# A change to a kernel

A Trainium2 kernel in Tile. Each change is traced through the code before it is run; then its result is given, and at the end why.

## The inputs

From the reference program:

~~~python
D_MODEL = 1024
BATCH = 1
SEQ = 2048
DEPTH = 1
DEC_BATCH = 1
DEC_SEQ = 32
PAST_LEN = 1024
CHUNK = 64
BAND_CHUNKS = 8
ATT_WINDOW = BAND_CHUNKS * CHUNK
A_HEADS = 8
A_HEAD_DIM = D_MODEL // 16
A_WIDTH = A_HEADS * A_HEAD_DIM
REL_MAX = 128
N_REL = (CHUNK - 1) + REL_MAX + 1
B_HEADS = 8
B_HEAD_DIM = D_MODEL // 16
B_WIDTH = B_HEADS * B_HEAD_DIM
B_QKV = 3 * B_WIDTH
CONV_W = 4
GDN_CHUNK = 64
SPLIT_SIZES = (A_WIDTH, A_WIDTH, A_WIDTH, A_WIDTH, B_QKV, B_WIDTH, B_HEADS, B_HEADS, D_MODEL, D_MODEL)
IN_DIM = 4 * A_WIDTH + B_QKV + B_WIDTH + 2 * B_HEADS + 2 * D_MODEL
ALPHA = (2 * DEPTH) ** 0.25
BETA = (8 * DEPTH) ** -0.25
LN_EPS = 1e-5
NORM_EPS = 1e-6
kernel_name = 'hybrid_chunkband_gdn_streaming_step'
~~~

The reference program's inputs, by name, type and shape:

~~~text
x_prompt: float32 [1, 2048, 1024]
x_sample: float32 [1, 32, 1024]
cache_attn_k: float32 [1, 1, 512, 8, 64]
cache_attn_v: float32 [1, 1, 512, 8, 64]
state_conv: float32 [1, 1, 3, 1536]
state_gdn: float32 [1, 1, 8, 64, 64]
ln0_g: float32 [1024]
ln0_b: float32 [1024]
w_in: float32 [1, 1024, 6160]
rel_bias: float32 [1, 8, 192]
conv_w: float32 [1, 4, 1536]
a_log: float32 [1, 8]
dt_bias: float32 [1, 8]
gdn_norm_w: float32 [1, 64]
w_branch_a: float32 [1, 512, 1024]
w_branch_b: float32 [1, 512, 1024]
w_out: float32 [1, 1024, 1024]
ln_g: float32 [1, 1024]
ln_b: float32 [1, 1024]
~~~

## The kernel

This version passes the check below. Parts that the changes do not touch are left out, as marked.

~~~python
import heapq
import math
from collections import deque
from contextlib import ExitStack
import concourse.bass as bass
import concourse.tile as tile
from concourse import mybir
from concourse._compat import with_exitstack
from concourse.masks import make_identity
F32 = mybir.dt.float32
F32R = mybir.dt.float32r
F16 = mybir.dt.float16
# ... lines 13 to 16 left out
PSUM = bass.MemoryType.PSUM
DRAM = bass.MemoryType.DRAM
P = 128
D = 1024
KD = D // P
SEQ = 2048
DEC = 32
T = SEQ + DEC
HALF = SEQ // 2
NH = 8
NP = NH // 2
HD = 64
CH = 64
BAND = 512
KEYS = BAND + P
NREL = 192
# ... lines 33 to 42 left out
NPAR, NSIDE = 4, 3
# ... lines 44 to 49 left out
for _p in range(1, NP):
    ORDER += [(_p, 0), (_p, 1), (_p, 2), (_p - 1, 3)] + [None] * FILL[_p]
ORDER += [(NP - 1, 3)]
# ... lines 53 to 62 left out
AB_BLOCKS = [[(0, 512, 0), (512, 512, 0)], [(0, 512, 0), (512, 512, 0), (HALF, DEC, 0)]]
HCOLS = [HALF, HALF + DEC]
HS = (slice(0, HD), slice(HD, P))
class Stream:
    def __init__(self, gen, clock):
        self.gen, self.clock, self.last = gen, clock, None
class Gate:
    def __init__(self, flow, n):
        self.flow, self.free, self.queue = flow, [0.0] * n, deque()
    def ask(self, s):
# ... lines 73 to 75 left out
        else:
            self.queue.append(s)
    def give(self):
        t = self.flow.cur.clock
        if self.queue:
            s = self.queue.popleft()
            s.clock = max(s.clock, t)
# ... lines 83 to 88 stand in the diff
    def ask(self, s):
        if self.at is None:
            self.queue.append(s)
        else:
            s.clock = max(s.clock, self.at)
            self.flow.push(s)
    def done(self):
        self.at = self.flow.cur.clock
# ... lines 97 to 100 left out
class Queue:
    def __init__(self, flow):
        self.items, self.count = deque(), Gate(flow, 0)
    def put(self, x):
        self.items.append(x)
        self.count.give()
    def get(self):
        yield self.count
        return self.items.popleft()
class Flow:
    def __init__(self):
        self.heap, self.n, self.busy = [], 0, {}
        self.cur = Stream(None, 0.0)
# ... lines 114 to 116 left out
    def start(self, gen, at=None):
        self.push(Stream(gen, self.cur.clock if at is None else at))
    def run(self, until=None):
        outer = self.cur
        while self.heap and (until is None or until.at is None):
            s = heapq.heappop(self.heap)[2]
            self.cur = s
# ... lines 124 to 127 left out
            if what is None:
# ... lines 129 to 134 left out
        outer.clock = max(outer.clock, self.cur.clock)
        self.cur = outer
        assert until is None or until.at is not None, "a stream waits for good"
    def spend(self, key, cost):
        s = self.cur
        if key == "PE":
            t = s.clock if s.last == key else s.clock + HOP_PE
        else:
            t = s.clock + (HOP_SAME if s.last == key else HOP)
        t = max(t, self.busy.get(key, 0.0)) + cost
        self.busy[key] = s.clock = t
        s.last = key
    def transfer(self, queue, size):
        start = max(self.cur.clock + 0.2, self.busy.get(queue, 0.0)) + 0.5
# ... lines 149 to 157 left out
class Engine:
    def __init__(self, flow, eng, key):
        self.flow, self.eng, self.key, self.table = flow, eng, key, False
    def price(self, name, a, k):
# ... lines 162 to 173 left out
        far = any(getattr(x, "space", None) == PSUM for x in ins + [out])
# ... lines 175 to 178 left out
        more = sum(not isinstance(k.get(x, 0.0), (int, float, type(None)))
                   for x in ("scale", "bias", "accum_out", "scalar1", "scalar2"))
        if self.key == "S":
# ... lines 182 to 185 left out
            return (0.05 if far else 0.093) + 0.093 * more + n / 1200.0
        fast = name in ("tensor_copy", "tensor_scalar") and not far
        return (0.125 if far else 0.068) + 0.06 * more * fast + n / (1920.0 if fast else 960.0)
# ... lines 189 to 197 left out
def trunk(ctx: ExitStack, tc: tile.TileContext, x_p, x_s, cache_k, cache_v, st_conv, st_gdn,
# ... lines 199 to 201 left out
    ctx.enter_context(tc.manual_schedule())
    flow = Flow()
    V = Engine(flow, nc.vector, "V")
    S = Engine(flow, nc.scalar, "S")
    G = Engine(flow, nc.gpsimd, "G")
    PE = Engine(flow, nc.tensor, "PE")
    nc.scalar.preload_act_table_set("exp_and_others")
    def dma(dst, src, eng=nc.sync):
        eng.dma_start(dst, src)
        n = 4
        for k in dst.shape:
            n *= k
        n = max(n, n // (4 * dst.shape[-1]) * 768)
# ... lines 215 to 229 stand in the diff
    gc_dram = dram.tile([NH, GCOLS], F32, name="gc_dram")
    ext_row = dram.tile([NH, 768], F32, name="ext_row")
    ext_dram = [dram.tile([P, 768], F32, name=f"ext_dram{h}") for h in range(NH)]
    kst_dram = [dram.tile([P, 2, BAND], F16, name=f"kst_d{p}") for p in range(NP)]
    v_dram = [dram.tile([P, BAND], F32, name=f"v_d{p}") for p in range(NP)]
# ... lines 235 to 243 left out
    state = const.tile([P, NP, HD], F32, name="state")
    state_s = const.tile([P, NP, HD], F32, name="state_s")
# ... lines 246 to 260 left out
    def power(out, sums):
        yield bank["b"]
        ps = pt("b")
        PE.matmul(ps[:, 0:1], tiny[:], sums, start=True, stop=True)
        yield
        V.tensor_scalar(out=out, in0=ps[:, 0:1], scalar1=1e-24, scalar2=None, op0=ALU.add)
# ... lines 267 to 270 left out
        V.tensor_scalar(out=out.bitcast(I32), in0=out.bitcast(I32), scalar1=0x7F800000, scalar2=None,
                        op0=ALU.bitwise_and)
    def norm_params(sp):
# ... lines 274 to 277 left out
        ps = pt("b")
# ... lines 279 to 284 left out
        V.scalar_tensor_tensor(out=top[:, 0], in0=ln0gT[:], scalar=-1.0, in1=ln0gT[:], op0=ALU.mult, op1=ALU.max)
        V.scalar_tensor_tensor(out=top[:, 1], in0=ln0bT[:], scalar=-1.0, in1=ln0bT[:], op0=ALU.mult, op1=ALU.max)
        V.scalar_tensor_tensor(out=top[:, 0], in0=top[:, 0], scalar=D ** 0.5, in1=top[:, 1], op0=ALU.mult, op1=ALU.add)
        V.tensor_tensor(out=top[:, 1], in0=top[:, 0], in1=top[:, 0], op=ALU.mult)
        V.tensor_reduce(out=h_scale[:, 0:1], in_=top[:, 1], axis=AX.X, op=ALU.add)
        yield
        yield from power(h_scale[:, 1:2], h_scale[:, 0:1])
        V.reciprocal(out=h_scale[:, 2:3], in_=h_scale[:, 1:2])
        V.tensor_scalar(out=ln0gT[:], in0=ln0gT[:], scalar1=h_scale[:, 1:2], scalar2=None, op0=ALU.mult)
        V.tensor_scalar(out=ln0bT[:], in0=ln0bT[:], scalar1=h_scale[:, 1:2], scalar2=None, op0=ALU.mult)
        scaled.done()
    def setup(sp):
# ... lines 297 to 304 left out
        for p in range(NP):
# ... lines 306 to 317 left out
        ps = pt("b")
# ... lines 319 to 322 left out
        V.tensor_scalar(out=gnw[:], in0=ps[:, 84:85], scalar1=0.5, scalar2=None, op0=ALU.mult)
        bank["b"].give()
        yield
        S.activation(out=nalog[:], in_=alog[:], func=AF.Exp)
        V.tensor_scalar(out=nalog[:], in0=nalog[:], scalar1=-1.0, scalar2=None, op0=ALU.mult)
    def setup2(sp):
        rr = sp.tile([NH, NREL], F32, name="rr")
        yield dma(rr[:], rel_rev)
# ... lines 331 to 350 left out
    def build_h(half, xpool, nx):
# ... lines 352 to 363 left out
        def one(b, t, rows):
# ... lines 365 to 370 left out
            st = xpool.tile([P, 2, 6], F32, tag="st", bufs=nx, name=f"st{gt}")
# ... lines 372 to 384 left out
            todo = [2, 2, 2]
# ... lines 386 to 444 left out
    class Job:
        def __init__(self, half, wid, src, evac=None, key=None, cols=P, blocks=None):
            self.wid = wid
            self.half, self.src, self.evac, self.cols, self.key, self.slots = half, src, evac, cols, key, ()
            self.end = self.two = False
            self.blocks = blocks or BLOCKS[half]
# ... lines 451 to 477 left out
        for _ in range(NRAW):
            yield raw_gate
        front_w.done()
    def divide():
        while True:
# ... lines 483 to 486 left out
            sc = w_scale[:, job.wid:job.wid + 1]
# ... lines 488 to 508 left out
    def multiply():
        while True:
            some, todo = [], [(0, 0)]
            while todo:
                bi, which = todo.pop(0)
                if which == len(some):
                    some.append((yield from q_w.get()))
                    job = some[which][0]
                    if which == 0:
                        todo = [(b, w) for b in range(len(job.blocks)) for w in range(1 + job.two)][1:]
# ... lines 519 to 524 left out
                job, wh, wl = some[which]
                c0, n, gcol = job.blocks[bi]
# ... lines 527 to 530 left out
                yield bank["pj"]
                ps = pt("pj")
# ... lines 533 to 540 left out
                for k in range(KD):
                    PE.matmul(ps[:, 0:n], wh[:, k], hl[:, k, :], start=False, stop=(k == KD - 1))
                    if k == KD - 1:
                        last = bi == len(job.blocks) - 1
                        if job.end and (bi == 0 or last):
                            h_free[0 if bi == 0 else 1].give()
                        if last:
# ... lines 548 to 550 left out
                if job.end and job.half == 1:
                    if last:
# ... lines 553 to 557 left out
    w_ready = {(br, k, c): mark() for br in range(2) for k in range(NP) for c in range(2)}
    w_ready.update({("o", k, c): mark() for k in range(KD) for c in range(2)})
    def split(hi, lo, wr, give, eng, t, m):
        yield t
        S.copy(out=hi, in_=wr)
# ... lines 563 to 567 left out
    def split_w(br, k, c, wr, t, give=None):
# ... lines 569 to 571 left out
    def claim_w(br):
# ... lines 573 to 579 left out
        ts = [pool.tile([P, NP, 512], F32R, tag=n, bufs=1, name=f"w{n}{br}") for n in names]
        wres[br] = [ts[0::2], ts[1::2]]
        claimed[br].done()
    def leave():
        for _ in range(2):
# ... lines 585 to 587 left out
    def carries():
        for src, dst in ((carry, nc_p), (carry_s, nc_s)):
            for q in range(3):
# ... lines 591 to 593 left out
                ps = pt("b")
# ... lines 595 to 602 left out
    def job_gate(half, br, f):
        def evac(bi, c0, n, gcol, ps):
# ... lines 605 to 607 left out
            bank["pj"].give()
            yield
            yield dma(sig_dram[br][f][:, gcol:gcol + n], t[:, 0:n])
            sig_slots.give()
        wid = 32 + 8 * br + f
        return Job(half, wid, [(0, w_in[wid])], evac)
# ... lines 614 to 619 stand in the diff
        done = mark()
        def chunked(ap):
            return ap.rearrange("p (c i) -> p c i", i=CH)
# ... lines 623 to 628 left out
        def diag(name, bufs):
            ts = []
            for i in range(bufs):
                t = bp.tile([P, 8, P], F32, name=f"{name}{i}")
                V.memset(t[:], 0.0)
                ts.append(t)
# ... lines 635 to 642 stand in the diff
        class Block:
            pass
        def block(p, b):
# ... lines 646 to 648 left out
            k.prep, k.side = mark(), mark()
            if p is None:
                k.nch = NP
                k.gcol, k.beta = col[:, 0, :, nch_all - 1], col[:, 1, :, nch_all - 1]
                k.negc = negc[:, :, nch_all - 1]
                k.state = [state_s[:, q, :] for q in range(NP)]
            else:
# ... lines 656 to 658 left out
                k.negc = negc[:, p, cs]
                k.state = [state[:, p, :]] * 8
            return k
        blocks = [[block(p, b) for b in range(2)] for p in range(NP)]
        sample = block(None, 0) if last else None
        order = [k for pair in blocks for k in pair]
        if last:
            order.append(sample)
            sample.qk = bp.tile([P, 2, NP * CH], F32, name="qk_s")
            sample.v = bp.tile([P, NP * CH], F32, name="v_s")
            sample.z = bp.tile([P, NP, DEC], F32, name="z_s")
            G.memset(sample.qk[:], 0.0)
            G.memset(sample.v[:], 0.0)
# ... lines 672 to 679 stand in the diff
            def decay(bi, c0, n):
                w = max(n, CH)
                ab = raw[:, c0:c0 + w] if bi < 2 else raw_s[:, 0:w]
                t1 = bp.tile([P, 512], F32, tag="ex", bufs=1, name="row1")[0:NH]
                t2 = bp.tile([P, 8, HD], F32, tag="e_in", bufs=1, name="row2")[0:NH].rearrange("p c i -> p (c i)")
                yield tail_slot
# ... lines 686 to 692 left out
                V.tensor_scalar(out=be, in0=be, scalar1=0.5, scalar2=0.5, op0=ALU.mult, op1=ALU.add)
# ... lines 694 to 698 left out
                V.scalar_tensor_tensor(out=t2[:, 0:n], in0=a, scalar=0.0, in1=t1[:, 0:n], op0=ALU.max, op1=ALU.add)
                V.tensor_scalar(out=t2[:, 0:n], in0=t2[:, 0:n], scalar1=nalog[:], scalar2=None, op0=ALU.mult)
                V.tensor_tensor_scan(out=ab[0:NH, 0:w], data0=reset[:, 0:w], data1=t2[:, 0:w], initial=0.0,
                                     op0=ALU.mult, op1=ALU.add)
                tail_slot.give()
# ... lines 704 to 707 left out
                cps = pt("b")[:, 0:nb * 40].rearrange("p (c r) -> p c r", r=40)
# ... lines 709 to 719 left out
                nv = negc[:, :, cb:cb + nb]
# ... lines 721 to 725 left out
            def evac(bi, c0, n, gcol, ps):
                nonlocal raw, raw_s
                if bi == 0:
                    raw = bp.tile([P, 32, 32], F32, tag="sys_p", bufs=2, name="ab")[:].rearrange("p j i -> p (j i)")
                    G.memset(raw[0:40, 0:HALF], 0.0)
                    if last:
# ... lines 732 to 737 left out
                V.scalar_tensor_tensor(out=ab[0:40], in0=ps[0:40, 0:n], scalar=inv[0:40], in1=ab[0:40], op0=ALU.mult,
                                       op1=ALU.add)
                bank["pj"].give()
                yield
                V.tensor_scalar(out=ab[0:NH], in0=ab[0:NH], scalar1=dtb[:], scalar2=None, op0=ALU.add)
                S.activation(out=ab[32:40], in_=ab[32:40], func=AF.Tanh, scale=0.5)
                yield
                decays.put(lambda: decay(bi, c0, n))
            return evac, ()
        def conv(raw, f, n, out):
# ... lines 748 to 750 left out
            for t in range(1, 4):
                V.scalar_tensor_tensor(out=acc[:, 0:n], in0=raw[:, t:t + n], scalar=cwT[:, f, t:t + 1],
                                       in1=acc[:, 0:n], op0=ALU.mult, op1=ALU.add)
# ... lines 754 to 757 left out
            V.scalar_tensor_tensor(out=out, in0=e[:, 0:n], scalar=1.0, in1=acc[:, 0:n], op0=ALU.add, op1=ALU.mult)
            yield
        def worker(todo):
            while True:
                f = yield from todo.get()
                yield from f()
        def job_conv(p, i):
            f = 4 * i + p
            raw = raw_s = None
            def begin():
# ... lines 768 to 770 left out
                if last:
                    raw_s = bp.tile([P, 3 + DEC], F32, tag="raw_s", bufs=2, name=f"raws{p}{i}")
                    G.tensor_copy(raw_s[:, 0:3], carry_s[:, f, :])
            def finish(b):
                k = blocks[p][b]
# ... lines 776 to 784 left out
                if b == 1:
                    G.tensor_copy(carry[:, f, :], raw[:, HALF:HALF + 3])
                    if last:
                        G.tensor_copy(carry_s[:, f, :], raw_s[:, DEC:DEC + 3])
                        cs = slice(p * CH, p * CH + DEC)
                        yield from conv(raw_s, f, DEC, sample.qk[:, i, cs] if i < 2 else sample.v[:, cs])
                        if p == NP - 1 and i:
                            (sample.qk_ready if i == 1 else sample.v_ready).done()
                    raw_slots.give()
            def evac(bi, c0, n, gcol, ps):
# ... lines 795 to 801 left out
                bank["pj"].give()
                yield
                if bi == 0:
                    todo.put(lambda: finish(0))
                elif bi == len(BLOCKS[half]) - 1:
                    todo.put(lambda: finish(1))
            return evac, (raw_slots,)
        def job_z(p):
            def evac(bi, c0, n, gcol, ps):
# ... lines 811 to 815 left out
                V.scalar_tensor_tensor(out=t[:, 0:m], in0=t[:, 0:m], scalar=1.0, in1=ps[:, 0:m],
                                       op0=ALU.add, op1=ALU.mult)
                if m < n:
                    V.scalar_tensor_tensor(out=sample.z[:, p, :], in0=t[:, m:n], scalar=1.0, in1=ps[:, m:n],
                                           op0=ALU.add, op1=ALU.mult)
                bank["pj"].give()
# ... lines 822 to 824 left out
                if bi == 0:
                    blocks[p][0].z_ready.done()
                elif bi == len(BLOCKS[half]) - 1:
                    blocks[p][1].z_ready.done()
                    if last and p == NP - 1:
                        sample.z_ready.done()
            return evac, ()
        def prep():
            yield decay_done
            for k in order:
                yield e_slot
                nch = k.nch
                n = nch * CH
                gcb = k.gcb = bp.tile([P, 512], F32, tag="gcb", bufs=1, name="gcb")
                g0 = half * HALF
                for h in range(2):
                    if k.p is None:
                        src = gc_dram[:].rearrange("(p h) t -> h p t", h=2)[h:h + 1, :, SEQ:SEQ + CH]
                        t = dma(chunked(gcb[HS[h], 0:n]), src.to_broadcast([HD, NP, CH]))
                    else:
                        c0 = g0 + k.b * 512
                        t = dma(gcb[HS[h], 0:n], gc_dram[2 * k.p + h:2 * k.p + h + 1, c0:c0 + n].to_broadcast([HD, n]))
                yield t
                e_in = k.e_in = bp.tile([P, 8, HD], F32, tag="e_in", bufs=1, name="e_in")
                V.tensor_tensor(out=e_in[:, 0:nch], in0=chunked(gcb[:, 0:n]), in1=bcast(k.gcol, nch), op=ALU.subtract)
                yield
                for h in range(2):
                    G.affine_select(out=hv(e_in, h)[:, 0:nch], in_=hv(e_in, h)[:, 0:nch],
                                    pattern=[[0, nch], [1, HD]], base=0, channel_multiplier=-1,
                                    compare_op=ALU.is_ge, fill=NEG)
# ... lines 855 to 861 stand in the diff
                S.activation(out=ex[:, 0:n], in_=gcb[:, 0:n], func=AF.Exp)
                S.activation(out=s_k, in_=s_k, func=AF.Exp)
                yield
                V.tensor_copy(s_l, chunked(ex[:, 0:n])[:, :, CH - 1])
                k.prep.done()
        def lengths(k, i, ss, ps, sq):
# ... lines 868 to 874 left out
            for h in range(2):
                V.tensor_scalar(out=hv(ss, h)[:, i, 0:nch], in0=sv[:, 0:nch, h], scalar1=0.25, scalar2=NORM_EPS,
                                op0=ALU.mult, op1=ALU.add)
# ... lines 878 to 881 left out
        def by_token(src, nch, put):
            m = nch // 2
            yield bank["b"]
            ps = pt("b")
# ... lines 886 to 893 left out
            bank["b"].give()
            yield
        def side(k, ss):
# ... lines 897 to 904 stand in the diff
                yield
            e_slot.give()
            swap = bp.tile([P, 2, 8], F32, tag="low", bufs=3, name="swap")
            for h in range(2):
                S.copy(out=swap[HS[1 - h], :, 0:nch], in_=k.sc[HS[h], 0:3:2, 0:nch])
            yield
            def scale(i, o, h):
                x = k.sc[HS[h], 2 * i, o:nch:2] if o == h else swap[HS[o], i, o:nch:2]
                return x.unsqueeze(2).to_broadcast([HD, nch // 2, HD])
            def put_k(o, h, v):
                V.tensor_tensor(out=k.kdb[HS[h], o:nch:2, HS[h]], in0=v, in1=scale(1, o, h), op=ALU.mult)
            def put_v(o, h, v):
                x = scale(0, o, h)
                if k.p is None:
                    V.tensor_tensor(out=k.v_t[HS[h], o:nch:2], in0=v, in1=x, op=ALU.mult)
                else:
# ... lines 921 to 928 stand in the diff
            bank["b"].give()
            if k.p is not None:
                qk_slots.give()
            G.tensor_tensor(out=k.rr[:, 0:nch], in0=ss[:, 0, 0:nch], in1=expo[:, 0, 0:nch], op=ALU.pow)
            yield k.v_ready
            yield from by_token(k.v, nch, put_v)
            if k.p is not None:
                v_slots.give()
            k.side.done()
        def local():
            for k in order:
                yield from system(k)
# ... lines 941 to 958 stand in the diff
            bank["b"].give()
            inv = bp.tile([P, 8], F32, tag="inv", bufs=2, name="inv")
            V.reciprocal(out=inv[:, 0:nch], in_=ss[:, 1, 0:nch])
# ... lines 962 to 965 left out
            for g0 in range(0, nch, 4):
                g1 = min(nch, g0 + 4)
                yield bank["b"]
                ps = pt("b")
                for c in range(g0, g1):
                    PE.matmul(ps[:, (c - g0) * P:(c - g0 + 1) * P], kb[:, c, :], qk[:, :, c * CH:(c + 1) * CH],
# ... lines 972 to 974 left out
                V.tensor_tensor(out=p_c[:, g0:g1], in0=pv[:, :, 1, :], in1=e_p[:, g0:g1], op=ALU.mult)
                yield
                for h in range(2):
                    V.tensor_tensor(out=qkb[HS[h], g0:g1, HS[h]], in0=hv(pv, h)[:, :, 0, :],
# ... lines 979 to 985 stand in the diff
            q_sys.put((k, t))
            flow.start(side(k, ss))
        def solve():
            while True:
                k, t = yield from q_sys.get()
                sys_p = bp.tile([P, 32, 32], F32, tag="sys_p", bufs=2, name="sys_p")
                sys_u = bp.tile([P, 8, 32], F32, tag="sys_u", bufs=2, name="sys_u")
                sys_t = bp.tile([P, 8, 32], F32, tag="sys_t", bufs=2, name="sys_t")
                G.memset(sys_u[:], 0.0)
# ... lines 995 to 1006 stand in the diff
                nr = j // 4 + 1
                w = 31 - j
                if nr == 1:
                    V.tensor_scalar(out=sys_t[:, 0, 0:w], in0=sys_p[:, j, j + 1:32], scalar1=sys_u[:, 0, j:j + 1],
                                    scalar2=None, op0=ALU.mult)
                else:
                    V.tensor_tensor(out=sys_t[:, 0:nr, 0:w], in0=sys_u[:, 0:nr, j:j + 1].to_broadcast([P, nr, w]),
                                    in1=sys_p[:, j:j + 1, j + 1:32].to_broadcast([P, nr, w]), op=ALU.mult)
                V.tensor_tensor(out=sys_u[:, 0:nr, j + 1:32], in0=sys_u[:, 0:nr, j + 1:32],
# ... lines 1016 to 1025 stand in the diff
            yield t
            tu_t = bp.tile([P, 8, 32], F32, tag="tu_t", bufs=1, name="tu_t")
            V.transpose(out=tu_t[:, 0:nch], in_=tu[:, 0:nch])
            for h in range(2):
                for b in range(2):
                    r0 = h * HD + b * 32
                    S.copy(out=ub[r0:r0 + 32, 0:nch, r0:r0 + 32], in_=tu[r0:r0 + 32, 0:nch])
# ... lines 1033 to 1035 left out
            for h in range(2):
                r0 = h * HD
                yield bank["ba"[h]]
                ps = pt("ba"[h])
                banks_.append(ps)
                for c in range(nch):
                    PE.matmul(ps[r0 + 32:r0 + 64, c * 32:(c + 1) * 32], p_c[r0:r0 + 32, c, 32:64], tu_t[r0:r0 + 32, c, :],
# ... lines 1043 to 1053 left out
                              tu[r0:r0 + 32, c, :], start=True, stop=True)
            yield
            for h in range(2):
                r0 = h * HD
# ... lines 1058 to 1104 stand in the diff
            n = nch * CH
            yield tail_slot
            sq = bp.tile([P, 512], F32, tag="po", bufs=2, name="sqo")
            S.activation(out=chunked(sq[:, 0:n]), in_=k.v_t[:, 0:nch], func=AF.Square)
# ... lines 1109 to 1111 left out
            V.tensor_reduce(out=m0, in_=chunked(sq[:, 0:n]), axis=AX.X, op=ALU.add)
            lens = k.rr[:, 0:nch]
            if k.p is not None:
# ... lines 1115 to 1120 left out
            V.tensor_scalar(out=m0, in0=m0, scalar1=1.0 / HD, scalar2=NORM_EPS, op0=ALU.mult, op1=ALU.add)
# ... lines 1122 to 1126 left out
            G.tensor_tensor(out=k.v_t[:, 0:nch], in0=k.v_t[:, 0:nch], in1=bcast(m2, nch), op=ALU.mult)
# ... lines 1128 to 1130 left out
            if k.p is None:
                gb = bp.tile([P, NP, DEC], F32, tag="gs", bufs=1, name="gs")
                for h in range(2):
                    yield bank["a"]
                    ps = pt("a")
                    for c in range(nch):
                        PE.matmul(ps[HS[h], c * CH:(c + 1) * CH], k.v_t[HS[h], c, :], ident[HS[h], HS[h]],
# ... lines 1138 to 1141 left out
                    for q in range(NP):
# ... lines 1143 to 1145 left out
            else:
# ... lines 1147 to 1151 left out
                ps = pt("a")
                for c in range(4):
                    PE.transpose(ps[:, c * P:(c + 1) * P], k.v_t[:, 2 * c:2 * c + 2, :].rearrange("p c d -> p (c d)"), ident[:])
# ... lines 1155 to 1160 left out
                                           scalar=gz[:], in1=zv, op0=ALU.mult, op1=ALU.mult)
                bank["a"].give()
                yield
# ... lines 1164 to 1186 stand in the diff
        KW = base + HALF
        done = mark()
        vf_slot, vt_slots, kst_slots, q_slots, z_slots, turn_slot = gate(1), gate(2), gate(2), gate(2), gate(1), gate(1)
        ro_slots, bias_slots, vs_slot, sample_slot = gate(2), [gate(2), gate(1)], gate(2), gate(1)
        last_block = len(BLOCKS[half]) - 1
        class Pair:
            pass
        low_q = []
        for i in range(2):
# ... lines 1196 to 1198 left out
            low_q.append(t)
        pairs = []
        for p in range(NP):
# ... lines 1202 to 1206 left out
            pairs.append(k)
        def biases():
            for k in pairs:
                k.bias = []
                for h in range(2):
                    yield bias_slots[h]
                    b = ap.tile([P, KEYS], F32, tag=f"bias{h}", bufs=2 - h, name=f"bias{k.p}{h}")
                    k.bias.append(b)
# ... lines 1215 to 1222 left out
        def rows_out(src, n, dst, p):
            for t in range(0, n, P):
                m = min(P, n - t)
                yield bank["b"]
                ps = pt("b")
# ... lines 1228 to 1230 left out
                S.copy(out=ro[:m], in_=ps[:m, 0:P])
# ... lines 1232 to 1235 left out
        def job_v(k):
            p = k.p
            vf = vt = t0 = None
            def begin():
# ... lines 1240 to 1242 left out
                t0 = dma(vf[:, 0:BAND], v_dram[p][:]) if last else 0.0
            def rest():
                if not last:
# ... lines 1246 to 1253 left out
                for t in range(0, KW // P, 4):
# ... lines 1255 to 1258 left out
                    ps = pt("b")
# ... lines 1260 to 1264 left out
                    S.copy(out=vt[:, t:t + 4, 0, :], in_=pv)
# ... lines 1266 to 1270 left out
                if last:
# ... lines 1272 to 1274 left out
                    ps = pt("b")
                    PE.transpose(ps[:DEC, 0:P], vf[:, KW:KW + DEC], ident[:])
                    k.v_s = ap.tile([DEC, P], F32, tag="v_s", bufs=2, name="v_s")
                    S.copy(out=k.v_s[:], in_=ps[:DEC, 0:P])
# ... lines 1279 to 1282 left out
            def evac(bi, c0, n, gcol, ps):
# ... lines 1284 to 1286 left out
                bank["pj"].give()
# ... lines 1288 to 1514 left out
        def sample(k):
# ... lines 1516 to 1599 left out
    def all_jobs():
        for half in range(2):
            for what in [None] * HEAD[half] + ["ab"] + ORDER:
                if what is None:
                    yield rest[half].pop(0)
                elif what == "ab":
                    yield Job(half, 48, [(0, w_ab[:, :, 0:NH]), (32, w_ab[:, :, NH:2 * NH])], key=(1, None, 0), cols=HD,
                              blocks=AB_BLOCKS[half])
# ... lines 1608 to 1618 left out
        ahead, half = [], None
# ... lines 1620 to 1637 left out
    def last_weights():
        x_t = []
        for _ in range(3):
            yield x_slots
            x_t.append(fp.tile([P, D], F32, tag="xt", bufs=3, name="wr")[:])
# ... lines 1643 to 1688 left out
        S.copy(out=ghi[:, p, 0:n], in_=glo[:, p, 0:n].bitcast(F32))
# ... lines 1690 to 1709 left out
    def order(b):
        todo = [(f, br) for f in range(KD) for br in range(2)]
# ... lines 1712 to 1714 left out
    def merge():
        yield jobs_done
        for b in range(NB):
# ... lines 1718 to 1747 left out
            for f, br in order(b):
# ... lines 1749 to 1767 left out
                def evac(f=f, sg=sg, ps=ps, t=t, parts=parts, both=both):
                    yield t
                    V.scalar_tensor_tensor(out=sg[:, 0:n], in0=sg[:, 0:n], scalar=1.0, in1=ps[:, 0:n],
                                           op0=ALU.add, op1=ALU.mult)
# ... lines 1772 to 1778 left out
            for t in (2, 0, 1) if n > FB else (0, 1):
# ... lines 1780 to 1783 left out
                for c in range(2):
                    cs = slice(c * 512, (c + 1) * 512)
                    name = ("pj", "b")[c]
                    yield bank[name]
                    ps = pt(name)
# ... lines 1789 to 1804 left out
    def sg_ahead():
        yield jobs_near
        for b in range(NB):
            n = FB if b < NB - 1 else FW
            for f, br in order(b):
# ... lines 1810 to 1815 left out
    class Rows:
# ... lines 1817 to 1824 left out
    def x_load(w, gt, rows):
        w.ready, w.half_done = mark(), mark()
        w.xt = xt = fp.tile([P, D], F32, tag="xt", bufs=3, name="xt")
        w.st = fp.tile([P, 2, 6], F32, tag="fst", bufs=3, name="fst")
        yield dma(xt[:rows], x_s if rows < P else x_p[gt * P:(gt + 1) * P, :])
        yield rows_ready
        V.tensor_scalar(out=xt[:rows], in0=xt[:rows], scalar1=mv[:rows, gt, 0:1],
                        scalar2=mv[:rows, gt, 1:2], op0=ALU.subtract, op1=ALU.mult)
# ... lines 1833 to 1836 left out
        eng.tensor_tensor(out=xt[:rows], in0=xt[:rows], in1=rowv["l0b"][:rows], op=ALU.add)
        w.ready.done()
    def finish(w, gt, rows, c, ps, end):
# ... lines 1840 to 1843 left out
        for part in parts:
            V.scalar_tensor_tensor(out=xt[:rows, cs], in0=part, scalar=0.5, in1=xt[:rows, cs],
                                   op0=ALU.mult, op1=ALU.add)
        bank[("pj", "b")[c]].give()
        yield
        V.bn_stats(out=w.st[:rows, c, :], in_=xt[:rows, cs])
# ... lines 1850 to 1855 left out
        V.bn_aggr(out=m2[:rows], in_=w.st[:rows])
        V.tensor_scalar(out=m2[:rows, 1:2], in0=m2[:rows, 1:2], scalar1=LN_EPS, scalar2=None, op0=ALU.add)
# ... lines 1858 to 1861 left out
        V.scalar_tensor_tensor(out=xt[:rows], in0=xt[:rows], scalar=m2[:rows, 0:1], in1=rowv["lng"][:rows],
                               op0=ALU.subtract, op1=ALU.mult)
        yield
        V.scalar_tensor_tensor(out=xt[:rows], in0=xt[:rows], scalar=m2[:rows, 1:2], in1=rowv["lnb"][:rows],
                               op0=ALU.mult, op1=ALU.add)
        yield
        yield dma(y_s if rows < P else y_p[gt * P:(gt + 1) * P, :], xt[:rows])
# ... lines 1869 to 1875 stand in the diff
        flow.start(setup(xp), 20.0)
        flow.start(setup2(xp), 30.0)
        flow.start(spread(), 100.0)
# ... lines 1879 to 1881 left out
    for half in range(2):
        stack, make, done = phase_b(half)
        enter(1, half, make)
        flow.run(done)
        stack.close()
        if half:
            wr_pool.append(ctx.enter_context(tc.tile_pool(name="wr0", bufs=1)))
            wr_open.done()
            gp = ctx.enter_context(tc.tile_pool(name="gp", bufs=1, reuse_waits="tile"))
            for gen in (load_g(), sg_ahead(), merge()):
                flow.start(gen)
        ap, stack, make, done = phase_a(half)
        enter(0, half, make)
        if half == 0:
            flow.start(build_h(1, ap, 4), flow.cur.clock + AHEAD)
        if half == 0:
            flow.run(done)
            flow.run(l_ready[1][8])
            stack.close()
        else:
            for p in range(NP):
                dma(ng_p[2 * p:2 * p + 2].rearrange("h k v -> (h k) v"), state[:, p, :])
                dma(ng_s[2 * p:2 * p + 2].rearrange("h k v -> (h k) v"), state_s[:, p, :])
            flow.start(carries(), flow.cur.clock + 20.0)
            flow.run(done)
            stack.close()
    fp = ctx.enter_context(tc.tile_pool(name="fp", bufs=1, reuse_waits="tile"))
# ... lines 1909 to 1912 left out
    fr = ctx.enter_context(tc.tile_pool(name="fr", bufs=1, side="right", reuse_waits="tile"))
# ... lines 1914 to 1920 left out
def kernel(**inputs):
# ... lines 1922 to 1926 left out
    a = {k: np.asarray(v) for k, v in inputs.items()}
# ... lines 1928 to 1940 left out
    arrays = {k: np.ascontiguousarray(v) for k, v in arrays.items()}
# ... lines 1942 to 1945 left out
    args = [nc.dram_tensor("in_" + k, v.shape, _mybir.dt.from_np(v.dtype), kind="ExternalInput").ap()
            for k, v in arrays.items()]
# ... lines 1948 to 1950 left out
    r = _run(nc, [{"in_" + k: v for k, v in arrays.items()}], core_ids=[0]).results[0]
    shapes = [(1, SEQ, D), (1, DEC, D), (1, 1, BAND, NH, HD), (1, 1, BAND, NH, HD), (1, 1, 3, 1536),
              (1, 1, NH, HD, HD), (1, 1, DEC, NH, HD), (1, 1, DEC, NH, HD), (1, 1, 3, 1536), (1, 1, NH, HD, HD)]
    return tuple(r["out_" + k].reshape(s) for (k, _), s in zip(outs, shapes))
~~~

## The check

Each version is built for the chip and then run in the instruction-level simulator with its race detector on. The run must end, and the outputs must be finite and agree with the reference within bounds. A version can fail by a data race, a semaphore race, a deadlock, NaN or inf, wrong values, a read of memory that it has not written, or a refusal by the build. The simulator fills memory that was never written with NaN and refuses most reads of bytes that still belong to an earlier tile. Tile gives a tile its slot at its first write; tiles of one tag take their slots in the order in which the code first writes them, while other ready work may be reordered; a deadlock over slots is found when the kernel is built.

## Change 1, to the kernel above

~~~diff
--- before.py
+++ after.py
@@ -83,6 +83,16 @@
             self.flow.push(s)
         else:
             self.free.append(t)
+class Places(Gate):
+    def __init__(self, flow, n):
+        super().__init__(flow, n)
+        self.numbers = deque(range(n))
+    def take(self):
+        yield self
+        return self.numbers.popleft()
+    def back(self, i):
+        self.numbers.append(i)
+        self.give()
 class Mark:
     def __init__(self, flow):
         self.flow, self.at, self.queue = flow, None, []
@@ -215,15 +225,22 @@
         return flow.transfer("SP" if eng is nc.sync else "S", n)
     def gate(n):
         return Gate(flow, n)
+    def places(n):
+        return Places(flow, n)
     def mark():
         return Mark(flow)
     const = ctx.enter_context(tc.tile_pool(name="const", bufs=1))
     psum = ctx.enter_context(tc.tile_pool(name="psum", bufs=1, space=PSUM))
     dram = ctx.enter_context(tc.tile_pool(name="dram", bufs=1, space=DRAM))
-    banks = {"pj": 2, "a": 3, "b": 2, "c": 1}
+    banks = {"pj": 2, "b": 2}
     bank = {k: gate(n) for k, n in banks.items()}
+    bank_pool = {k: psum for k in banks}
+    def open_banks(stack, name, **more):
+        pool = stack.enter_context(tc.tile_pool(name=name, bufs=1, space=PSUM, reuse_waits="tile"))
+        for k, n in more.items():
+            banks[k], bank[k], bank_pool[k] = n, gate(n), pool
     def pt(tag):
-        return psum.tile([P, 512], F32, tag=tag, bufs=banks[tag], name=tag)
+        return bank_pool[tag].tile([P, 512], F32, tag=tag, bufs=banks[tag], name=tag)
     g_dram = [dram.tile([NP, P, T], F32, name=f"g{b}") for b in range(2)]
     sig_dram = [[dram.tile([P, T], F32, name=f"sig{b}{f}") for f in range(KD)] for b in range(2)]
     z_dram = [dram.tile([P, SEQ], F32, name=f"z{p}") for p in range(NP)]
@@ -614,6 +631,7 @@
     rest = [[job_gate(half, br, f) for br in range(2) for f in range(KD)] for half in range(2)]
     def phase_b(half):
         stack = ExitStack()
+        open_banks(stack, f"psb{half}", a=2, x=2)
         bp = stack.enter_context(tc.tile_pool(name=f"bp{half}", bufs=1, reuse_waits="tile"))
         last = half == 1
         nch_all = HALF // CH + last
@@ -635,8 +653,9 @@
             return ts
         k_bd, qk_bd = (diag(n, NPAR) for n in ("k_bd", "qk_bd"))
         q_bd, kd_bd, u_bd = (diag(n, NSIDE) for n in ("q_bd", "kd_bd", "u_bd"))
-        pd = [dram.tile([32, 1024], F32, name=f"sol_p{half}{i}") for i in range(NSIDE)]
-        ud = [dram.tile([32, 1024], F32, name=f"sol_u{half}{i}") for i in range(NSIDE)]
+        pd = [dram.tile([32, 1024], F32, name=f"sol_p{half}{i}") for i in range(2 * NP + last)]
+        ud = [dram.tile([32, 1024], F32, name=f"sol_u{half}{i}") for i in range(2 * NP + last)]
+        p_cs, v_ts = ([bp.tile([P, 8, HD], F32, name=f"{x}{i}") for i in range(NSIDE)] for x in ("p_c", "v_t"))
         col = bp.tile([P, 2, NP, nch_all], F32, name="col")
         negc = bp.tile([P, NP, nch_all], F32, name="negc")
         decay_done = mark()
@@ -672,8 +691,8 @@
         for n, k in enumerate(order):
             k.n = n
         raw_slots, qk_slots, v_slots = gate(2), gate(NQK), gate(2)
-        par_slots, side_slots, u_slots = gate(NPAR), gate(NSIDE), gate(NSIDE)
-        e_slot, tail_slot, p_slots, vt_slots = gate(1), gate(2), gate(NSIDE), gate(NSIDE)
+        par_slots, side_slots, u_slots, p_slots, vt_slots = (places(n) for n in (NPAR, NSIDE, NSIDE, NSIDE, NSIDE))
+        e_slot, tail_slot = gate(1), gate(2)
         todo, decays, q_sys = Queue(flow), Queue(flow), Queue(flow)
         def job_ab():
             raw = raw_s = None
@@ -855,7 +874,7 @@
                 yield
                 S.activation(out=e_in[:, 0:nch], in_=e_in[:, 0:nch], func=AF.Exp)
                 yield
-                k.sc = bp.tile([P, 4, 8], F32, tag="sc", bufs=7, name="sc")
+                k.sc = bp.tile([P, 4, 8], F32, tag="sc", bufs=9, name="sc")
                 s_k, s_l = (k.sc[:, i, 0:nch] for i in (2, 3))
                 V.tensor_tensor(out=s_k, in0=chunked(gcb[:, 0:n])[:, :, CH - 1], in1=k.gcol, op=ALU.subtract)
                 ex = k.ex = bp.tile([P, 512], F32, tag="ex", bufs=1, name="ex")
@@ -897,8 +916,8 @@
             nch = k.nch
             n = nch * CH
             G.tensor_tensor(out=k.sc[:, 0, 0:nch], in0=ss[:, 1, 0:nch], in1=expo[:, 1, 0:nch], op=ALU.pow)
-            yield side_slots
-            k.qb, k.kdb = q_bd[k.n % NSIDE], kd_bd[k.n % NSIDE]
+            k.sn = yield from side_slots.take()
+            k.qb, k.kdb = q_bd[k.sn], kd_bd[k.sn]
             for h in range(2):
                 V.tensor_tensor(out=bdv(k.qb, h, nch), in0=chunked(hv(k.qk, h)[:, 0, 0:n]),
                                 in1=chunked(hv(k.ex, h)[:, 0:n]), op=ALU.mult)
@@ -921,8 +940,8 @@
                     V.tensor_tensor(out=by_halves(k.v_t[HS[h]], 1)[:, :, o::2], in0=by_halves(v, 0),
                                     in1=by_halves(x, 0), op=ALU.mult)
             yield from by_token(k.qk[:, 1, :], nch, put_k)
-            yield vt_slots
-            k.v_t = bp.tile([P, 8, HD], F32, tag="v_t", bufs=NSIDE, name="v_t")
+            k.vn = yield from vt_slots.take()
+            k.v_t = v_ts[k.vn]
             yield bank["b"]
             ps = pt("b")
             yield from lengths(k, 0, ss, ps, k.v_t)
@@ -941,18 +960,18 @@
         def system(k):
             nch = k.nch
             n = nch * CH
-            yield par_slots
+            k.par = yield from par_slots.take()
             yield k.qk_ready
             yield k.prep
-            yield p_slots
-            kb, qkb = k.kb, k.qkb = k_bd[k.n % NPAR], qk_bd[k.n % NPAR]
-            p_c = k.p_c = bp.tile([P, 8, HD], F32, tag="p_c", bufs=NSIDE, name="p_c")
+            k.pn = yield from p_slots.take()
+            kb, qkb = k.kb, k.qkb = k_bd[k.par], qk_bd[k.par]
+            p_c = k.p_c = p_cs[k.pn]
             qk, e_in, sc = k.qk, k.e_in, k.sc
             s_p = sc[:, 1, 0:nch]
             for h in range(2):
                 (S.copy if h else V.tensor_copy)(out=bdv(kb, h, nch), in_=chunked(hv(qk, h)[:, 1, 0:n]))
-            ss = bp.tile([P, 2, 8], F32, tag="ss", bufs=6, name="ss")
-            k.rr = bp.tile([P, 8], F32, tag="rr", bufs=7, name="rr")
+            ss = bp.tile([P, 2, 8], F32, tag="ss", bufs=9, name="ss")
+            k.rr = bp.tile([P, 8], F32, tag="rr", bufs=9, name="rr")
             yield bank["b"]
             ps = pt("b")
             yield from lengths(k, 1, ss, ps, p_c)
@@ -979,7 +998,7 @@
                                     in1=hv(e_in, h)[:, g0:g1], op=ALU.mult)
                 bank["b"].give()
                 yield
-            dv = pd[k.n % NSIDE][:].rearrange("(c k) (j i) -> k j c i", k=4, i=32)
+            dv = pd[k.n][:].rearrange("(c k) (j i) -> k j c i", k=4, i=32)
             for q in range(4):
                 b = q % 2
                 t = dma(dv[q][:, 0:nch], p_c[q * 32:q * 32 + 32, 0:nch, b * 32:b * 32 + 32])
@@ -995,12 +1014,12 @@
                 for g in range(4):
                     G.memset(sys_u[g * 32:(g + 1) * 32].rearrange("p r i -> p (r i)")[:, g::36], 1.0)
                 yield t
-                p0 = pd[k.n % NSIDE][:]
+                p0 = pd[k.n][:]
                 yield dma(sys_p[:].rearrange("p j i -> p (j i)"),
                           bass.AP(p0.tensor, p0.offset, [[0, 4], [1024, 32], [1, 1024]]))
                 yield from substitute(sys_p, sys_u, sys_t)
                 for g in range(4):
-                    t = dma(ud[k.n % NSIDE][:].rearrange("s (r g i) -> g s r i", g=4, i=32)[g], sys_u[g * 32:(g + 1) * 32])
+                    t = dma(ud[k.n][:].rearrange("s (r g i) -> g s r i", g=4, i=32)[g], sys_u[g * 32:(g + 1) * 32])
                 flow.start(inverse(k, t))
         def substitute(sys_p, sys_u, sys_t):
             for j in range(31):
@@ -1016,10 +1035,10 @@
                                 in1=sys_t[:, 0:nr, 0:w], op=ALU.subtract)
                 yield
         def inverse(k, t):
-            yield u_slots
-            k.ub = u_bd[k.n % NSIDE]
+            k.un = yield from u_slots.take()
+            k.ub = u_bd[k.un]
             nch, ub, p_c = k.nch, k.ub, k.p_c
-            u0 = ud[k.n % NSIDE][:]
+            u0 = ud[k.n][:]
             yield t
             tu = bp.tile([P, 8, 32], F32, tag="tu", bufs=1, name="tu")
             t = dma(tu[:, 0:nch], bass.AP(u0.tensor, u0.offset, [[32, P], [4096, nch], [1, 32]]))
@@ -1058,47 +1077,40 @@
                 S.copy(out=ub[r0:r0 + 32, 0:nch, r0 + 32:r0 + 64],
                        in_=banks_[h][r0:r0 + 32, 256:256 + nch * 32].rearrange("p (c i) -> p c i", i=32))
                 bank["ba"[h]].give()
-            p_slots.give()
+            p_slots.back(k.pn)
             yield k.side
             k.ready.done()
-        def chain():
-            for k in order:
+        x_banks = places(2)
+        xb = [pt("x") for _ in range(2)]
+        left = [len(order)]
+        def chain(some):
+            for k in some:
                 yield k.ready
+                xn = yield from x_banks.take()
                 sc, v_t = k.sc, k.v_t
                 for c in range(k.nch):
                     st = k.state[c]
                     vc = v_t[:, c if k.p is None else c % 4 * 2 + c // 4, :]
-                    yield bank["a"]
-                    xs = pt("a")
-                    PE.matmul(xs[:, 0:HD], k.kb[:, c, :], st, start=True, stop=True)
-                    yield bank["a"]
-                    os_ = pt("a")
-                    PE.matmul(os_[:, 0:HD], k.qb[:, c, :], st, start=True, stop=False)
-                    flow.cur.last = None
-                    r = bp.tile([P, HD], F32, tag="r", bufs=2, name="r")
-                    V.scalar_tensor_tensor(out=r[:], in0=xs[:, 0:HD], scalar=k.negc[:, c:c + 1],
-                                           in1=vc, op0=ALU.mult, op1=ALU.add)
-                    bank["a"].give()
-                    yield bank["a"]
-                    ys = pt("a")
-                    PE.matmul(ys[:, 0:HD], k.ub[:, c, :], r[:], start=True, stop=True)
-                    yield
-                    vn = bp.tile([P, HD], F32, tag="vn", bufs=2, name="vn")
-                    V.tensor_scalar(out=vn[:], in0=ys[:, 0:HD], scalar1=sc[:, 1, c:c + 1], scalar2=None, op0=ALU.mult)
-                    bank["a"].give()
-                    yield
-                    yield bank["c"]
-                    ds_ = pt("c")
-                    PE.matmul(ds_[:, 0:HD], k.kdb[:, c, :], vn[:], start=True, stop=True)
-                    PE.matmul(os_[:, 0:HD], k.qkb[:, c, :], vn[:], start=False, stop=True)
-                    V.scalar_tensor_tensor(out=st, in0=st, scalar=sc[:, 3, c:c + 1], in1=ds_[:, 0:HD],
-                                           op0=ALU.mult, op1=ALU.add)
-                    bank["c"].give()
-                    S.copy(out=vc, in_=os_[:, 0:HD])
-                    bank["a"].give()
-                    yield
-                for g in (par_slots, side_slots, u_slots):
-                    g.give()
+                    xs, os_, ys, ds_ = (xb[xn][:, (c % 2 * 4 + i) * HD:(c % 2 * 4 + i + 1) * HD] for i in range(4))
+                    PE.matmul(xs, k.kb[:, c, :], st, start=True, stop=True)
+                    r = bp.tile([P, HD], F32, tag=f"r{xn}", bufs=2, name="r")
+                    V.scalar_tensor_tensor(out=r[:], in0=xs, scalar=k.negc[:, c:c + 1], in1=vc, op0=ALU.mult, op1=ALU.add)
+                    yield
+                    PE.matmul(ys, k.ub[:, c, :], r[:], start=True, stop=True)
+                    yield
+                    vn = bp.tile([P, HD], F32, tag=f"vn{xn}", bufs=2, name="vn")
+                    V.tensor_scalar(out=vn[:], in0=ys, scalar1=sc[:, 1, c:c + 1], scalar2=None, op0=ALU.mult)
+                    yield
+                    PE.matmul(ds_, k.kdb[:, c, :], vn[:], start=True, stop=True)
+                    PE.matmul(os_, k.qb[:, c, :], st, start=True, stop=False)
+                    PE.matmul(os_, k.qkb[:, c, :], vn[:], start=False, stop=True)
+                    V.scalar_tensor_tensor(out=st, in0=st, scalar=sc[:, 3, c:c + 1], in1=ds_, op0=ALU.mult, op1=ALU.add)
+                    S.copy(out=vc, in_=os_)
+                    yield
+                x_banks.back(xn)
+                par_slots.back(k.par)
+                side_slots.back(k.sn)
+                u_slots.back(k.un)
                 flow.start(tail(k))
         def tail(k):
             nch = k.nch
@@ -1164,23 +1176,27 @@
                 for i in range(2):
                     t = dma(g_dram[1][k.p][:, cs[i]].rearrange("(h e) t -> e h t", h=2), gb[HS[i]])
                 yield t
-            vt_slots.give()
+            vt_slots.back(k.vn)
             if k.p is None:
                 yield
                 for q in range(NP):
                     dma(g_dram[1][q][:, SEQ:T], gb[:, q, :])
             tail_slot.give()
-            if k is order[-1]:
+            left[0] -= 1
+            if not left[0]:
                 done.done()
         def make(p, i):
             if p is None:
                 return job_ab()
             return job_conv(p, i) if i < 3 else job_z(p)
-        for g in (worker(todo), worker(decays), prep(), local(), solve(), solve(), chain()):
+        for g in (worker(todo), worker(decays), prep(), local(), solve(), solve()):
             flow.start(g)
+        for some in blocks + ([[sample]] if last else []):
+            flow.start(chain(some))
         return stack, make, done
     def phase_a(half):
         stack = ExitStack()
+        open_banks(ctx if half else stack, f"psa{half}", a=3, c=1)
         ap = stack.enter_context(tc.tile_pool(name=f"ap{half}", bufs=1, reuse_waits="tile"))
         last = half == 1
         base = BAND if last else 0
@@ -1869,7 +1885,9 @@
         x_slots.give()
         if end:
             all_done.done()
-    with tc.tile_pool(name="x0", bufs=1, reuse_waits="tile") as xp:
+    with ExitStack() as stack0:
+        open_banks(stack0, "ps0", a=3)
+        xp = stack0.enter_context(tc.tile_pool(name="x0", bufs=1, reuse_waits="tile"))
         flow.start(norm_params(xp))
         flow.start(build_h(0, xp, 8))
         flow.start(fetch(marked()), 2.0)
~~~

### Trace

1. The diff, hunk by hunk:
   - `Places(Gate)` adds a deque of numbers, with `take` and `back`.
   - The permanent PSUM pool shrinks to pj 2 and b 2. `open_banks` opens pools per phase.
   - Phase b opens a=2, x=2. `pd` and `ud` grow from NSIDE=3 tiles to `2 * NP + last`. `p_c` and `v_t` become 3 fixed SBUF tiles each.
   - par, side, u, p and vt become `Places`. `sc` goes from 7 to 9 buffers.
   - `side` takes `k.sn` and `k.vn`. `system` takes `k.par` and `k.pn`. `ss` and `rr` go to 9 buffers.
   - `pd` and `ud` are indexed by `k.n` in `system`, `solve` and `inverse`. `inverse` takes `k.un`.
   - `chain` is split per pair, with all four products in one x bank.
   - `tail` returns `k.vn` and counts down `left[0]`.
   - Phase a opens a=3, c=1. The first stage opens a=3.

2. PSUM space. The base is 2+2=4 banks. Phase b adds 2+2 for 8, phase a adds 3+1 for 8, and the first stage adds 3 for 7. PSUM has 8 banks of 2 KiB per partition, and [P, 512] F32 is exactly one. `stack.close()` stands before each next opening, and `stack0` ends before the half loop. Phase a of half 1 opens on `ctx` because later code keeps using those banks. The space fits.

3. Can a number be handed to two holders? `take` yields the gate and then pops; `back` appends the number before `give`. With n=3, three grants pop 0, 1, 2, and a fourth stream queues until one `back`. If another stream resumes first it may pop a different number, but grants never exceed numbers. Every use of the old holder has been issued by then, so the dependency tracking on the fixed tile covers the reuse.

4. Accumulation in a shared x bank. Columns are `(c % 2 * 4 + i) * HD`: c=0 gives 0..255, c=1 gives 256..511, and c=7 gives 256..511, all inside the bank. Per the Trainium skill's PSUM page, a start matmul clears the written bits of the whole bank on the quadrants it writes, but not the data. The only two-step group is os_: `k.qb ... start=True, stop=False` is followed directly by `k.qkb ... start=False, stop=True`. No yield lies between them, and the other chain holds the other bank. ds_ is a complete product before os_ starts, so its data survives.

5. Do V and S reads of one bank collide with each other or with PE? All four slices belong to one tile `xb[xn]`, and tracking serializes accesses of different engines to one bank within a tensor. V reads ds_, S then reads os_, and the next xs write waits for them. The engines are kept apart.

6. Order on the state. The `k.qb` product reading `st` now comes later but still precedes `V.scalar_tensor_tensor(out=st, ...)`, so it sees the old state. Within a pair, `for k in some` runs b=0 and then b=1. Pairs use separate `state[:, p, :]`, and the sample uses `state_s`. `r` and `vn` have tags per xn, so the two live chains do not share them.

7. Could the chains deadlock over places? `chain` takes an x bank only after `k.ready`, and holds it over work that needs no other place. `local` takes par in order, so b=0 of a pair precedes b=1. `inverse` calls can overtake with two solvers, but a cycle needs three later blocks to hold u while the earlier one still lacks it, with only four par places and one solver left to run them. The printed lines do not force that. The sample chain waits for its own `k.ready` and, like the other chains, for an x bank; it waits for no other chain's marks.

8. Completion. `left = [len(order)]` is 8 or 9, and each tail subtracts 1, so `done` fires after the last tail in any order. `k.vn`, `k.sn`, `k.pn`, `k.un` and `k.par` are all assigned before their `back`, through `yield k.side`, `k.ready` and the start of `tail`.

9. The fixed `p_cs` and `v_ts`. `lengths` gets them as scratch first, then the real values are written. Three of each existed before under tags, so the space is unchanged. `sc` grows by 2 x 128 bytes, and ss and rr are small.

10. Now `pd[k.n]`. In half 0, n runs 0..7, each with nch=8. The view `"(c k) (j i) -> k j c i", k=4` puts chunk c at rows 4c..4c+3, and `dma(dv[q][:, 0:nch], ...)` over q=0..3 writes rows 0..31. The solver then reads `[[0, 4], [1024, 32], [1, 1024]]`, which is rows 0..31. Every row is written.

11. Half 1, n=0..7: the tiles are new, `sol_p1{i}`, and again nch=8, so all 32 rows are written.

12. Half 1, the sample. `order.append(sample)` gives n=8, and `k.nch = NP` is 4. The writes `dv[q][:, 0:4]` cover c=0..3, which are rows 0..15 of `pd[8]`. The solver's load does not depend on nch: it reads all 32 rows. Who wrote rows 16..31? `pd[8]` is used by no other block, since only n=8 selects it. The printed code goes from the q loop's dma straight to `q_sys.put((k, t))`, so no fill stands there. The allocation `pd = [dram.tile(...)]` has no memset beside it either.

13. Why did this hold before? `pd[8 % 3]` is `pd[2]`, which blocks n=2 and n=5 had filled in all 32 rows. The sample then read stale but written, finite values for the unused systems. The private tile removes that earlier writer.

14. Where do those bytes go? They land in `sys_p` on partitions 32g+16..32g+31 for g=0..3. `substitute` works on all P partitions, as in `in0=sys_p[:, j, j + 1:32]`. Never-written memory is NaN, so `sys_t` and `sys_u` would carry NaN on those lanes. `ud[8]` is written in full from `sys_u`, and `inverse` reads `[[32, P], [4096, nch], [1, 32]]` with nch=4, elements 0..16383, which are rows 0..15. The outputs would stay clean, but the read of 16 x 1024 unwritten floats, and arithmetic on them, still happens.

15. Forecast. The one certain fault is the sample's load of rows 16..31 of `sol_p18`, which occurs in half 1 on any schedule. It should be met as a read of never-written memory at that DMA or the first vector operation on it. It could be reported as NaN on the way, and it would go unseen only if DRAM tiles escape the fill. Banks, groups, places and state order showed no fault.

Verdict before the run: it reads memory that it has not written, or goes out of bounds (chance of passing: 12 in 100).

### Result

The version produced NaN or inf.

~~~text
NonfiniteError: sol_p18_10241 has 65536 nan elements, 50%
~~~

## Trying a fix

Step 12 found it: `sol_p18` is `pd[8]`, whose rows 16 to 31 nobody writes. The load's four copies make 4 x 16 x 1024 = 65536 NaN of 131072, the message's 50%. Those rows need finite values before the load; `ud[8]` is written whole.

~~~diff
--- before.py
+++ after.py
@@ -689,4 +689,5 @@
             G.memset(sample.qk[:], 0.0)
             G.memset(sample.v[:], 0.0)
+            dma(pd[-1][4 * NP:32, :].rearrange("s (a e) -> (s a) e", e=NP * CH), sample.v[0:HD, :])
         for n, k in enumerate(order):
             k.n = n
~~~

The zeroed `sample.v` supplies 64 x 256 = 16384 floats, exactly rows 16 to 31, and zero systems leave the unused lanes finite. Tile orders the copy after the memset and before the conv overwrites `sample.v` and the solver loads `pd[8]`. No memory is added. The remaining risks are the extra early wait on the sync queue and a fault in the new chains or places that the stopped run hid; both look small. Chance of passing: 85 in 100.

The patched version passed the check.

The pass confirms that rows 16 to 31 were the only fault the check sees in this version, and that the new chains and places hold in it; the patched version was not run on a chip. For the check the patch cures the fault: the load now reads written zeros, and the private tiles stay. It costs one more DMA, whose wait for the memset can hold the sync queue. The printed lines show no second place to mend.

## Why change 1 failed

The check's own rule decides the case: memory never written holds NaN, DRAM tiles included. Before the change `pd[k.n % NSIDE]` gave the sample `pd[2]`, which blocks 2 and 5 had filled in all rows, so the surplus rows were stale but finite.

A chip is likely unharmed (not run). The Trainium skill's VectorE page says that each lane is an independent pipeline, and the `inverse` load with nch 4 reads only rows 0 to 15 of `ud`. The checker objects to data that no output uses.

On a chip. Only the checker objects to this; by the code and the pages no harm to the result on a chip follows (not run).

The trace in hindsight. The forecast was right about the cause; the check labels that read as NaN. Step 12 decided it, and step 14 counted the floats. The failing run settles step 15's doubt whether DRAM tiles escape the fill: they do not. Step 7 rests on a guess, "The printed lines do not force that", without running the places by hand; the patched version was built and passed, so no deadlock arose in it. That nch is 8 for the ordinary blocks, in steps 10 and 11, rests on left-out lines, though `k.state = [state[:, p, :]] * 8` supports it. The pass agrees with the conclusions of steps 2 to 6, 8 and 9, but tests none of them alone.

To carry over. When a change replaces rotating scratch tiles by one tile per block, compare the extent each block writes with the extent its consumer reads, above all for a shorter block: an earlier block may have filled the rest.
